# Rounding of the weight blocks for k10 and o0 moved from the GpSimd engine to the scalar engine, and the first norm's side loads issued later

A Trainium2 kernel in raw Bass, reviewed for correctness before it was run.

## The reference

~~~python
import math
import jax, jax.numpy as jnp
from jax import lax
import numpy as np
D_MODEL = 1024
BATCH = 1
SEQ = 512
DEPTH = 2
N_MEM = 256
D_FF = 2816
EPS = 1e-6
ROPE_THETA = 10000.0
GLA_HEADS = 4
GLA_DK = 64
GLA_DV = 128
GLA_RANK = 16
GLA_TAU = 16.0
GLA_CHUNK = 64
GLA_WIDTH = GLA_HEADS * GLA_DV
S5_GROUP = 16
S5_WIDTH = D_MODEL - GLA_WIDTH
S5_GROUPS = S5_WIDTH // S5_GROUP
S5_STATE = 64
S5_DT_MIN = 0.001
S5_DT_MAX = 0.1
ATT_HEADS = 8
ATT_KV_HEADS = 2
ATT_HEAD_DIM = D_MODEL // ATT_HEADS
IDX_HEADS = 8
IDX_DIM = 64
TOPK_MAX = 256
Q_BLOCK = 128
XA_HEADS = 4
XA_HEAD_DIM = D_MODEL // XA_HEADS
N_EVEN = (DEPTH + 1) // 2
N_ODD = DEPTH // 2
EV_SIZES = (GLA_HEADS * GLA_DK, GLA_HEADS * GLA_DK, GLA_WIDTH, GLA_WIDTH, GLA_RANK, S5_WIDTH)
OD_SIZES = (ATT_HEADS * ATT_HEAD_DIM, ATT_KV_HEADS * ATT_HEAD_DIM, ATT_KV_HEADS * ATT_HEAD_DIM,
            IDX_HEADS * IDX_DIM, IDX_DIM, IDX_HEADS)
EV_IN = sum(EV_SIZES)
OD_IN = sum(OD_SIZES)
kernel_name = "hybrid_gla_s5_dsa_macaron_memxattn"
def _splits(sizes):
    out, acc = [], 0
    for s in sizes[:-1]:
        acc += s
        out.append(acc)
    return out
def rmsnorm(x, g):
    xf = x.astype(jnp.float32)
    y = xf * lax.rsqrt(jnp.mean(xf * xf, axis=-1, keepdims=True) + EPS)
    return (y * g.astype(jnp.float32)).astype(x.dtype)
def rope_tables(positions, dim):
    inv = ROPE_THETA ** (-jnp.arange(0, dim, 2, dtype=jnp.float32) / dim)
    ang = positions.astype(jnp.float32)[..., None] * inv
    cos = jnp.cos(ang)
    sin = jnp.sin(ang)
    return jnp.concatenate([cos, cos], -1), jnp.concatenate([sin, sin], -1)
def apply_rope(x, cos, sin):
    xf = x.astype(jnp.float32)
    half = xf.shape[-1] // 2
    rot = jnp.concatenate([-xf[..., half:], xf[..., :half]], -1)
    return (xf * cos[:, :, None, :] + rot * sin[:, :, None, :]).astype(x.dtype)
def swiglu(h, w_gate, w_up, w_down):
    return (jax.nn.silu(h @ w_gate) * (h @ w_up)) @ w_down
def gla_mixer(q, k, v, r, a_low, w_a2, b_a, g_norm):
    f32 = jnp.float32
    Bsz, L, _ = q.shape
    C = GLA_CHUNK
    N = L // C
    log_a = jax.nn.log_sigmoid((a_low @ w_a2 + b_a).astype(f32)) / GLA_TAU
    def chunks(t, d):
        return t.reshape(Bsz, N, C, GLA_HEADS, d)
    qc = chunks(q.astype(f32), GLA_DK) * GLA_DK ** -0.5
    kc = chunks(k.astype(f32), GLA_DK)
    vc = chunks(v.astype(f32), GLA_DV)
    bc = jnp.cumsum(chunks(log_a, GLA_DK), axis=2)
    b_last = bc[:, :, -1]
    q_dec = qc * jnp.exp(bc)
    k_inv = kc * jnp.exp(-bc)
    k_end = kc * jnp.exp(b_last[:, :, None] - bc)
    causal = jnp.tril(jnp.ones((C, C), dtype=bool))
    scores = jnp.where(causal, jnp.einsum('bnihd,bnjhd->bnhij', q_dec, k_inv), 0.0)
    o_intra = jnp.einsum('bnhij,bnjhe->bnihe', scores, vc)
    dS = jnp.einsum('bnjhd,bnjhe->nbhde', k_end, vc)
    decay = jnp.exp(b_last).transpose(1, 0, 2, 3)
    def step(S, inp):
        dec, ds = inp
        return dec[..., None] * S + ds, S
    S0 = jnp.zeros((Bsz, GLA_HEADS, GLA_DK, GLA_DV), f32)
    _, S_prev = lax.scan(step, S0, (decay, dS))
    o_inter = jnp.einsum('bnihd,nbhde->bnihe', q_dec, S_prev)
    o = (o_intra + o_inter).reshape(Bsz, L, GLA_HEADS, GLA_DV)
    o = o * lax.rsqrt(jnp.mean(o * o, axis=-1, keepdims=True) + EPS) * g_norm.astype(f32)
    o = o.reshape(Bsz, L, GLA_WIDTH) * jax.nn.silu(r.astype(f32))
    return o.astype(q.dtype)
def s5_mixer(u, lam_re, lam_im, log_dt, B_re, B_im, C_re, C_im, D, w_glu, b_glu):
    f32 = jnp.float32
    Bsz, L, _ = u.shape
    uf = u.astype(f32).reshape(Bsz, L, S5_GROUPS, S5_GROUP)
    lr = jnp.minimum(lam_re.astype(f32), -1e-4)
    li = lam_im.astype(f32)
    dt = jnp.exp(log_dt.astype(f32))[:, None]
    mag = jnp.exp(lr * dt)
    ab_re = mag * jnp.cos(li * dt)
    ab_im = mag * jnp.sin(li * dt)
    den = lr * lr + li * li
    nr = ab_re - 1.0
    f_re = (nr * lr + ab_im * li) / den
    f_im = (ab_im * lr - nr * li) / den
    Br = B_re.astype(f32)
    Bi = B_im.astype(f32)
    bb_re = f_re[..., None] * Br - f_im[..., None] * Bi
    bb_im = f_re[..., None] * Bi + f_im[..., None] * Br
    bu_re = jnp.einsum('gpc,blgc->blgp', bb_re, uf)
    bu_im = jnp.einsum('gpc,blgc->blgp', bb_im, uf)
    a_re = jnp.broadcast_to(ab_re, bu_re.shape)
    a_im = jnp.broadcast_to(ab_im, bu_im.shape)
    def combine(e1, e2):
        a1r, a1i, b1r, b1i = e1
        a2r, a2i, b2r, b2i = e2
        return (a1r * a2r - a1i * a2i,
                a1r * a2i + a1i * a2r,
                a2r * b1r - a2i * b1i + b2r,
                a2r * b1i + a2i * b1r + b2i)
    _, _, xr, xi = lax.associative_scan(combine, (a_re, a_im, bu_re, bu_im), axis=1)
    y = (jnp.einsum('gcp,blgp->blgc', C_re.astype(f32), xr)
         - jnp.einsum('gcp,blgp->blgc', C_im.astype(f32), xi)
         + D.astype(f32) * uf)
    y = jax.nn.gelu(y.reshape(Bsz, L, S5_WIDTH))
    y = y * jax.nn.sigmoid(y @ w_glu.astype(f32) + b_glu.astype(f32))
    return y.astype(u.dtype)
def dsa_mixer(hn, w_in, w_out, cos_a, sin_a, cos_i, sin_i):
    f32 = jnp.float32
    Bsz, L, _ = hn.shape
    q, k, v, qi, ki, wi = jnp.split(hn @ w_in, _splits(OD_SIZES), axis=-1)
    q = apply_rope(q.reshape(Bsz, L, ATT_HEADS, ATT_HEAD_DIM), cos_a, sin_a) * ATT_HEAD_DIM ** -0.5
    k = apply_rope(k.reshape(Bsz, L, ATT_KV_HEADS, ATT_HEAD_DIM), cos_a, sin_a)
    v = v.reshape(Bsz, L, ATT_KV_HEADS, ATT_HEAD_DIM)
    qi = apply_rope(qi.reshape(Bsz, L, IDX_HEADS, IDX_DIM), cos_i, sin_i)
    ki = apply_rope(ki.reshape(Bsz, L, 1, IDX_DIM), cos_i, sin_i)[:, :, 0]
    wi = wi * (IDX_HEADS ** -0.5 * IDX_DIM ** -0.5)
    topk = min(TOPK_MAX, L // 4)
    nb = L // Q_BLOCK
    group = ATT_HEADS // ATT_KV_HEADS
    def to_blocks(t):
        return t.reshape(Bsz, nb, Q_BLOCK, *t.shape[2:]).swapaxes(0, 1)
    qpos = jnp.arange(L, dtype=jnp.int32).reshape(nb, Q_BLOCK)
    kpos = jnp.arange(L, dtype=jnp.int32)
    bidx = jnp.arange(Bsz)[:, None, None]
    def block(args):
        qb, qib, wib, tq = args
        logits = jnp.einsum('bqhd,bsd->bqhs', qib, ki)
        score = jnp.einsum('bqhs,bqh->bqs', jax.nn.relu(logits).astype(f32), wib.astype(f32))
        score = jnp.where(kpos[None, None, :] <= tq[None, :, None], score, -jnp.inf)
        _, idx = lax.top_k(score, topk)
        valid = idx <= tq[None, :, None]
        k_sel = k[bidx, idx]
        v_sel = v[bidx, idx]
        qg = qb.reshape(Bsz, Q_BLOCK, ATT_KV_HEADS, group, ATT_HEAD_DIM)
        s = jnp.einsum('bqkgd,bqnkd->bqkgn', qg, k_sel).astype(f32)
        s = jnp.where(valid[:, :, None, None, :], s, -jnp.inf)
        p = jax.nn.softmax(s, axis=-1).astype(v.dtype)
        o = jnp.einsum('bqkgn,bqnkd->bqkgd', p, v_sel)
        return o.reshape(Bsz, Q_BLOCK, ATT_HEADS * ATT_HEAD_DIM)
    out = lax.map(block, (to_blocks(q), to_blocks(qi), to_blocks(wi), qpos))
    out = out.swapaxes(0, 1).reshape(Bsz, L, ATT_HEADS * ATT_HEAD_DIM)
    return out @ w_out
def cross_attn(hn, mem_n, wq, wk, wv, wo):
    Bsz, L, _ = hn.shape
    M = mem_n.shape[1]
    q = (hn @ wq).reshape(Bsz, L, XA_HEADS, XA_HEAD_DIM) * XA_HEAD_DIM ** -0.5
    k = (mem_n @ wk).reshape(Bsz, M, XA_HEADS, XA_HEAD_DIM)
    v = (mem_n @ wv).reshape(Bsz, M, XA_HEADS, XA_HEAD_DIM)
    s = jnp.einsum('bqhd,bmhd->bhqm', q, k).astype(jnp.float32)
    p = jax.nn.softmax(s, axis=-1).astype(hn.dtype)
    o = jnp.einsum('bhqm,bmhd->bqhd', p, v).reshape(Bsz, L, XA_HEADS * XA_HEAD_DIM)
    return o @ wo
def setup_inputs(seed: int = 0) -> dict:
    key = jax.random.key(seed)
    ks = iter(jax.random.split(key, 48))
    f32 = jnp.float32
    def w(shape, fan_in):
        return jax.random.normal(next(ks), shape, f32) * fan_in ** -0.5
    def gain(shape):
        return 1.0 + 0.02 * jax.random.normal(next(ks), shape, f32)
    def small(shape, s=0.01):
        return s * jax.random.normal(next(ks), shape, f32)
    x = jax.random.normal(next(ks), (BATCH, SEQ, D_MODEL), f32)
    mem = jax.random.normal(next(ks), (BATCH, N_MEM, D_MODEL), f32)
    offset = jax.random.randint(next(ks), (BATCH, 1), 0, 1024, dtype=jnp.int32)
    positions = offset + jnp.arange(SEQ, dtype=jnp.int32)[None, :]
    n_idx = jnp.arange(S5_STATE, dtype=f32)
    lam_re = -0.5 + small((N_EVEN, S5_GROUPS, S5_STATE))
    lam_im = math.pi * n_idx + small((N_EVEN, S5_GROUPS, S5_STATE))
    log_dt = jax.random.uniform(next(ks), (N_EVEN, S5_GROUPS), f32,
                                math.log(S5_DT_MIN), math.log(S5_DT_MAX))
    return {
        "x": x,
        "mem": mem,
        "positions": positions,
        "ffn1_norm": gain((DEPTH, D_MODEL)),
        "ffn1_w_gate": w((DEPTH, D_MODEL, D_FF), D_MODEL),
        "ffn1_w_up": w((DEPTH, D_MODEL, D_FF), D_MODEL),
        "ffn1_w_down": w((DEPTH, D_FF, D_MODEL), D_FF),
        "mix_norm": gain((DEPTH, D_MODEL)),
        "ev_w_in": w((N_EVEN, D_MODEL, EV_IN), D_MODEL),
        "ev_w_out": w((N_EVEN, GLA_WIDTH + S5_WIDTH, D_MODEL), GLA_WIDTH + S5_WIDTH),
        "gla_w_alpha": w((N_EVEN, GLA_RANK, GLA_HEADS * GLA_DK), GLA_RANK),
        "gla_b_alpha": small((N_EVEN, GLA_HEADS * GLA_DK), 0.1),
        "gla_norm": gain((N_EVEN, GLA_DV)),
        "s5_lambda_re": lam_re,
        "s5_lambda_im": lam_im,
        "s5_log_dt": log_dt,
        "s5_B_re": w((N_EVEN, S5_GROUPS, S5_STATE, S5_GROUP), 2 * S5_GROUP),
        "s5_B_im": w((N_EVEN, S5_GROUPS, S5_STATE, S5_GROUP), 2 * S5_GROUP),
        "s5_C_re": 0.5 * jax.random.normal(next(ks), (N_EVEN, S5_GROUPS, S5_GROUP, S5_STATE), f32),
        "s5_C_im": 0.5 * jax.random.normal(next(ks), (N_EVEN, S5_GROUPS, S5_GROUP, S5_STATE), f32),
        "s5_D": jax.random.normal(next(ks), (N_EVEN, S5_GROUPS, S5_GROUP), f32),
        "s5_w_glu": w((N_EVEN, S5_WIDTH, S5_WIDTH), S5_WIDTH),
        "s5_b_glu": small((N_EVEN, S5_WIDTH)),
        "od_w_in": w((N_ODD, D_MODEL, OD_IN), D_MODEL),
        "od_w_out": w((N_ODD, ATT_HEADS * ATT_HEAD_DIM, D_MODEL), ATT_HEADS * ATT_HEAD_DIM),
        "xa_norm": gain((DEPTH, D_MODEL)),
        "mem_norm": gain((D_MODEL,)),
        "xa_wq": w((DEPTH, D_MODEL, D_MODEL), D_MODEL),
        "xa_wk": w((DEPTH, D_MODEL, D_MODEL), D_MODEL),
        "xa_wv": w((DEPTH, D_MODEL, D_MODEL), D_MODEL),
        "xa_wo": w((DEPTH, D_MODEL, D_MODEL), D_MODEL),
        "ffn2_norm": gain((DEPTH, D_MODEL)),
        "ffn2_w_gate": w((DEPTH, D_MODEL, D_FF), D_MODEL),
        "ffn2_w_up": w((DEPTH, D_MODEL, D_FF), D_MODEL),
        "ffn2_w_down": w((DEPTH, D_FF, D_MODEL), D_FF),
        "final_norm": gain((D_MODEL,)),
    }
def reference(x, mem, positions, ffn1_norm, ffn1_w_gate, ffn1_w_up, ffn1_w_down, mix_norm,
              ev_w_in, ev_w_out, gla_w_alpha, gla_b_alpha, gla_norm, s5_lambda_re, s5_lambda_im,
              s5_log_dt, s5_B_re, s5_B_im, s5_C_re, s5_C_im, s5_D, s5_w_glu, s5_b_glu,
              od_w_in, od_w_out, xa_norm, mem_norm, xa_wq, xa_wk, xa_wv, xa_wo,
              ffn2_norm, ffn2_w_gate, ffn2_w_up, ffn2_w_down, final_norm):
    cos_a, sin_a = rope_tables(positions, ATT_HEAD_DIM)
    cos_i, sin_i = rope_tables(positions, IDX_DIM)
    mem_n = rmsnorm(mem, mem_norm)
    h = x
    for layer in range(DEPTH):
        h = h + 0.5 * swiglu(rmsnorm(h, ffn1_norm[layer]),
                             ffn1_w_gate[layer], ffn1_w_up[layer], ffn1_w_down[layer])
        hn = rmsnorm(h, mix_norm[layer])
        if layer % 2 == 0:
            e = layer // 2
            q, k, v, r, a_low, u = jnp.split(hn @ ev_w_in[e], _splits(EV_SIZES), axis=-1)
            o_gla = gla_mixer(q, k, v, r, a_low, gla_w_alpha[e], gla_b_alpha[e], gla_norm[e])
            o_s5 = s5_mixer(u, s5_lambda_re[e], s5_lambda_im[e], s5_log_dt[e], s5_B_re[e],
                            s5_B_im[e], s5_C_re[e], s5_C_im[e], s5_D[e], s5_w_glu[e], s5_b_glu[e])
            mix = jnp.concatenate([o_gla, o_s5], axis=-1) @ ev_w_out[e]
        else:
            o = layer // 2
            mix = dsa_mixer(hn, od_w_in[o], od_w_out[o], cos_a, sin_a, cos_i, sin_i)
        h = h + mix
        h = h + cross_attn(rmsnorm(h, xa_norm[layer]), mem_n,
                           xa_wq[layer], xa_wk[layer], xa_wv[layer], xa_wo[layer])
        h = h + 0.5 * swiglu(rmsnorm(h, ffn2_norm[layer]),
                             ffn2_w_gate[layer], ffn2_w_up[layer], ffn2_w_down[layer])
    return rmsnorm(h, final_norm)
_drawn_inputs = setup_inputs
def setup_inputs(seed=0):
    import zlib
    import numpy as np
    out = dict(_drawn_inputs(seed))
    spreads = {}
    factors = {'ffn1_norm': 3.173,
     'gla_norm': 4.651,
     's5_lambda_re': 8.0,
     's5_b_glu': 8.0,
     'xa_norm': 8.0,
     'mem_norm': 7.716,
     'ffn2_norm': 4.174,
     'final_norm': 2.946}
    for name, (base, spread) in spreads.items():
        noise = np.random.default_rng([zlib.crc32(name.encode()), seed]).standard_normal(out[name].shape)
        drawn = base * np.exp(spread * noise) if base else spread * noise
        out[name] = __import__('jax').numpy.asarray(drawn.astype(out[name].dtype))
    for name, factor in factors.items():
        out[name] = (out[name] * factor).astype(out[name].dtype)
    return out
~~~

## The kernel before

This version passed the check below.

Parts that the change does not touch are left out, as marked.

~~~python
from contextlib import ExitStack
import numpy as np
import concourse.bass as bass
from concourse import mybir
F32 = mybir.dt.float32
F32R = mybir.dt.float32r
I32 = mybir.dt.int32
ALU = mybir.AluOpType
ACT = mybir.ActivationFunctionType
AX = mybir.AxisListType
P = 128
T = 512
D = 1024
KC = D // P
MEM = 256
FF = 2816
FC = FF // P
EPS = 1e-6
BLK = 1024
HALF = BLK // 2
MAGIC = 12582912.0
TWO_PI_BELOW = 6.2831845
PI_BELOW = 3.1415925
TWO_PI_1, TWO_PI_2, TWO_PI_3 = 6.28125, 0.0019350051879882812, 3.0199159819e-07
GLA_HEADS, GLA_DK, GLA_DV, GLA_CHUNK, GLA_TAU = 4, 64, 128, 64, 16.0
NCH = T // GLA_CHUNK
S5_TILES = 16
STRIDE = 4
NK = T // STRIDE
IN_BANKS = [4, 5, 6, 7]
OUT_BANK = 1
EV_BANKS = [2, 3, 0]
QB = T // P
TOPK = 128
IDX_HEADS, IDX_DIM = 8, 64
ATT_HEADS, ATT_DIM = 8, 128
XA_HEADS, XA_DIM = 4, 256
MASKED = -1.0e30
TAKEN = -3.0e38
XS_BANKS = [0, 6]
XO_BANKS = [(2, 4), (2, 4), (0, 1), (6, 7)]
FFN_BLOCKS = 3 * FC
FFN_AT = [0, 125, 191, 315]
EV_AT, EV_TILES = 66, 13
EV_V_AT = 79
RANK = 16
GLA_ORDER = (["k0", "g0", "g1"] + [f"k{t}" for t in range(1, 11)]
             + [name for t in range(5) for name in (f"o{t}", f"k{11 + t}")] + ["o5", "o6", "o7"])
GLA_AT = {name: EV_V_AT + 4 + i for i, name in enumerate(GLA_ORDER)}
def kv_block(l, t):
    if l:
        return OD_AT + OD_TILES + 3 + t
    return GLA_AT[f"k{t}"]
def od_block(u):
    return OD_AT + 3 + u
def od_bank(u):
    return [1, 0][u] if u < 2 else BANKS[u % 4 - 2]
def out_block(o, t):
    return OUT_AT[o] + t if o else GLA_AT[f"o{t}"]
OUT_AT = [None, 117, 291, 307]
XQ_AT = [109, 299]
LONE = XQ_AT[0] - 1
OD_AT, OD_TILES = 257, 15
OD_V_KS = [range(0, 3), range(3, 6), range(6, 8)]
N_BLOCKS = 381
BANKS = [2, 4, 3, 5]
DOWN_BANKS = [0, 2, 4, 3, 5, 6, 7, 1]
DOWN_FIRST = [5, 6, 7, 0, 1, 2, 3, 4]
SSQ_BANK = 0
MEAN_BANK, Y_BANKS = 3, (1, 7)
Y_POOL = (6, 7)
RCOL_BANK = [6, 7]
GLU_BANKS = [0, 1, 0, 1]
OUT_CHUNKS = [(1, k) for k in range(4, 8)] + [(0, k) for k in range(4)]
EV_V_BANKS = [2, 3, 0, 4]
GO_BANKS = [2, 4, 6, 7]
def kv_bank(l, t):
    if l:
        return 1
    return [5, 3][t % 2] if t < 8 else [5, 6, 7, 6][(t - 8) // 2]
# ... lines 81 to 87 left out
TAP_BANKS = [1, 0, 1]
WARM = 11
X_PIECES = [0, 1, 2, 3, 4, 6]
NORM_TO = [0, 1, 1, 1, 0, 1, 1, 1]
FFN_NORM = [0, 3, 4, 7]
CONSTANTS_AT, TABLES_AT = [0, 2, 3, 4, 5], 6
OUT_NORM = [2, 3, 6, 7]
XQ_BASE, OD_BASE = [13, 36], 21
PAIRS = FFN_AT + XQ_AT + [EV_AT, OD_AT]
_SPLITS = [("n0", 8), ("h0", FC), ("n1", 8), ("y", 4), ("glu", 4), ("gla", 4), ("n2", 8), ("xa0", 8),
           ("n3", 8), ("h1", FC), ("n4", 8), ("h2", FC), ("n5", 8), ("att", 8), ("n6", 8), ("xa1", 8),
           ("n7", 8), ("h3", FC)]
BEFORE = {name: sum(n for _, n in _SPLITS[:i]) for i, (name, _) in enumerate(_SPLITS)}
X_LO_NORM = [BEFORE[f"n{i}"] for i in range(8)]
X_LO_HID = [BEFORE[f"h{i}"] for i in range(4)]
X_LO_GLA, X_LO_Y, X_LO_GLU, X_LO_ATT = (BEFORE[i] for i in ("gla", "y", "glu", "att"))
X_LO_XA = [BEFORE["xa0"], BEFORE["xa1"]]
OD_ORDER = [14, 10, 11, 12, 13] + list(range(10))
LOGITS = [(qb, hd + e) for qb, hd in ((3, 0), (2, 0), (3, 2), (2, 2), (3, 4), (2, 4), (3, 6), (2, 6),
                                      (1, 0), (1, 2), (1, 4), (1, 6)) for e in range(2)]
LOGIT_TILES = range(3, 9)
LOGIT_CHUNKS = (1, 5)
WI = IDX_HEADS
UNITS = [(g, qb) for qb in (0, 3, 2, 1) for g in range(2)]
FILL_BEHIND = (0, 1, 2, 3, 6)
UNIT_TR = [sum(qb + 1 for _, qb in UNITS[:i + 1]) for i in range(len(UNITS))]
V_GAIN = 0
V_MEMG = 72
V_GLAN = 80
V_BALPHA = 81
V_D = 83
V_BGLU = 87
V_LRE, V_LIM, V_LDT = 91, 107, 123
V_INVA, V_INVI = 139, 140
V_SIGNA, V_SIGNI = 141, 142
NV = 143
C_MAG, C_PH, C_PL = [16 * i for i in range(3)]
L_POW, G_POW = 0, 6
A_TIME = FC * T
A_MEM = 27 * T
ARENA = 31 * T
A_V = EV_TILES * T
A_TAU, A_BLOCKS = A_V, A_V + 3 * T
A_ROT = A_V + 4 * T
A_BIN = [23 * T, 29 * T, 27 * T, 21 * T]
A_CRAW, A_BRAW = 23 * T, 25 * T
A_CMASK, A_WAL = 29 * T, A_BLOCKS + P
A_BC = A_V + 4 * T
A_KINV = A_BC + 2 * T
A_KENDT = A_KINV + 2 * T
A_S = A_KENDT + 2 * T
A_O = A_S + 4 * T
A_ODV = OD_TILES * T
A_SC = A_ODV + 2 * T
A_TAB = FC * T
A_POS = A_TAB + 4 * T
A_P = A_TAB + 4 * T
A_P1 = A_TAB
A_PT = 10 * T
A_XP = 8 * T
A_XPT = A_XP + 4 * T
def build_trunk(nc, xT, memT, pos, vecs, w_alpha, s5b, s5bt, s5c, blocks, mats, mask, rows, stream, out):
    with ExitStack() as ctx:
        def sb(name, shape, dt=F32):
            return ctx.enter_context(nc.sbuf_tensor(name, shape, dt))
        sems = {}
        def S(name):
            if name not in sems:
                sems[name] = ctx.enter_context(nc.semaphore(name))
            return sems[name]
        ps = ctx.enter_context(nc.psum_tensor("ps", [P, 8, T], F32))
        h = sb("h", [P, KC, T])
        X = [sb(f"x{i}", [P, KC, 2, T], F32R) for i in range(2)]
        W = sb("w_split", [P, 2, 2, BLK], F32R)
# ... lines 162 to 180 left out
        s5_tables = nc.dram_tensor("s5_tables", (4, P, 2 * T), F32, kind="Internal").ap()
# ... lines 182 to 185 left out
        KT = kv[:, 0:4 * T].rearrange("p (n m) -> p n m", m=MEM)
        VM = kv[:, 4 * T:8 * T].rearrange("p (t d) -> p t d", t=2)
# ... lines 188 to 220 left out
        def _(sp):
            def load(b, s, half):
                c = slice(half * HALF, (half + 1) * HALF)
                src = stream[b] if isinstance(b, int) else stream[bass.ds(b, 1)].rearrange("a p n -> p (a n)")
                sp.dma_start(raw[:, s, c], src[:, c]).then_inc(S(f"raw{s}{'ab'[half]}"), 16)
            def reload(b, s, half):
                sp.wait_ge(split_ready if half else S("half_split"), b - 1)
                load(b, s, half)
            def piece(b, half, q):
                c = quarter(half, q)
                sp.dma_start(raw[:, b, c], stream[b][:, c]).then_inc(
                    S(f"raw{b}{'ab'[half]}") if q else S(f"piece{b}{'ab'[half]}"), 16)
            def tokens(at, n):
                sp.dma_start(h[:, at:at + n, :], xT[:, at:at + n, :]).then_inc(S(f"x_in{at}"), 16)
            tokens(0, 1)
            piece(1, 0, 0)
            tokens(1, 1)
            tokens(2, 1)
            piece(0, 1, 0)
            piece(1, 1, 0)
            tokens(3, 1)
            piece(0, 1, 1)
            piece(1, 1, 1)
            tokens(4, 2)
            tokens(6, 2)
            with sp.Fori(1, LONE // 2) as i:
                for e in range(2):
                    for half in range(2):
                        reload(i * 2 + e, e, half)
            for half in range(2):
                reload(LONE, 0, half)
            with sp.Fori(LONE // 2, N_BLOCKS // 2) as i:
                for e in range(2):
                    for half in range(2):
                        reload(i * 2 + (e + 1), 1 - e, half)
            for i, k in enumerate(Y_POOL):
                sp.wait_ge(S("y_pool"), i + 1)
                sp.dma_start(out[:, k, :], h[:, k, :]).then_inc(S("out_done"), 16)
        @block.gpsimd
        def _(pool):
            def split(b, half):
                s, c = b % 2, slice(half * HALF, (half + 1) * HALF)
                pool.wait_ge(S(f"raw{s}{'ab'[half]}"), 16 * (b // 2 + 1))
                if b >= 2:
                    pool.wait_ge(S("block_done") if half else S("half_done"), b - 1)
                pool.tensor_scalar(W[:, s, 0, c], raw[:, s, c], 1.0, 0.0, ALU.mult, ALU.add
                                   ).then_inc(S(f"w_hi{'ab'[half]}"), 1)
                pool.wait_ge(S(f"w_hi{'ab'[half]}"), b + 1)
                lo, hi, x = W[:, s, 1, c], W[:, s, 0, c], raw[:, s, c]
                if b == EV_AT + 4:
                    lo, hi, x = (by_rank(a)[:, :, i * RANK:(i + 1) * RANK] for a, i in ((hi, 1), (hi, 0), (x, 0)))
                pool.tensor_tensor(lo, x, hi.bitcast(F32), ALU.subtract
                                   ).then_inc(split_ready if half else S("half_split"), 1)
            def by_rank(x):
                return x.rearrange("p (k j) -> p k j", j=P)
            def split_piece(b, half, q):
                c, name = quarter(half, q), "ab"[half]
                pool.wait_ge(S(f"raw{b}{name}") if q else S(f"piece{b}{name}"), 16)
                if q:
                    pool.wait_ge(S("quarter"), 2 * half + b + 1)
                pool.tensor_scalar(W[:, b, 0, c], raw[:, b, c], 1.0, 0.0, ALU.mult, ALU.add
                                   ).then_inc(S(f"w_hi{name}") if q else S("quarter_hi"), 1)
                pool.wait_ge(*((S(f"w_hi{name}"), b + 1) if q else (S("quarter_hi"), 2 * half + b + 1)))
                pool.tensor_tensor(W[:, b, 1, c], raw[:, b, c], W[:, b, 0, c].bitcast(F32), ALU.subtract
                                   ).then_inc((split_ready if half else S("half_split")) if q else S("quarter"), 1)
            for half in range(2):
                for q in range(2):
                    for b in range(2):
                        split_piece(b, half, q)
            b = 2
            while b < N_BLOCKS:
                n = 2 if b in PAIRS else 1
                for half in range(2):
                    for e in range(n):
                        split(b + e, half)
                b += n
            pool.wait_ge(S("y_rows"), 1)
            for k in Y_POOL:
                pool.tensor_tensor(h[:, k, :], h[:, k, :], tu[:, 0, :], ALU.mult).then_inc(S("y_pool"), 1)
        @block.tensor
        def _(pe):
# ... lines 302 to 345 left out
            def tile(b, t, x, free=None, beside=None):
# ... lines 347 to 350 left out
                for k in range(KC):
                    if k == KC // 2:
                        m.then_inc(S("half_done"), 1)
                        pe.wait_ge(split_ready, b + 1)
                    if beside is not None:
                        beside(k)
                    m = tile_k(bank, slot, x, k, k == 0, k == KC - 1)
                m.then_inc(S("block_done"), 1)
            def project(n, at, nt, x, free_sem, free_base, per, waits0, waits1, between=None, beside=None):
                if n:
# ... lines 361 to 363 left out
                for k in range(KC):
# ... lines 365 to 380 left out
                    for t in range(min(2, nt)):
# ... lines 382 to 386 left out
                        if k == KC // 2 - 1:
                            m.then_inc(S("half_done"), 1)
                        if k == KC - 1:
                            m.then_inc(S("block_done"), 1)
                if beside is not None:
                    beside(0)
# ... lines 393 to 415 left out
            def ffn(f):
# ... lines 417 to 429 left out
                def down(b, slot, d4, lo, first):
                    pe.wait_ge(S("half_split"), b + 1)
                    pe.wait_ge(S("x_lo"), lo)
                    for i, nn in enumerate(DOWN_FIRST if first else range(8)):
                        if i == 4:
                            m.then_inc(S("half_done"), 1)
                            pe.wait_ge(split_ready, b + 1)
                        if first and nn == 0:
# ... lines 438 to 440 left out
                        m = down_k(slot, d4, b, nn, first, False)
                    m.then_inc(S("block_done"), 1)
                lo0 = X_LO_HID[f]
                for d in range(4):
# ... lines 445 to 450 left out
                for nn in range(8):
# ... lines 452 to 454 left out
                    if nn in (3, 4):
                        m.then_inc(S("half_done"), 1)
                    if nn == 7:
                        m.then_inc(S("block_done"), 1)
                    m = down_k((dn + 21) % 2, 1, 0, nn, False, True)
                    m.then_inc(S("down_out") if nn < 7 else S("block_done"), 1)
            def out_proj(o, chunks, lo, n_prev_free, beside=None):
                n = OUT_NORM[o]
                for s, v in n_prev_free:
                    pe.wait_ge(s, v)
                for t in range(8):
# ... lines 466 to 471 left out
                    for k in range(KC):
                        if k == KC // 2:
                            m.then_inc(S("half_done"), 1)
                            pe.wait_ge(split_ready, b + 1)
                        if t == 0:
# ... lines 477 to 479 left out
                        m = mm3(ps[:, BANKS[t % 4], :], W[:, b % 2, 0, c], W[:, b % 2, 1, c],
                                X[xi][:, xk, 0, :], X[xi][:, xk, 1, :], k == 0, k == KC - 1)
                    m.then_inc(S("block_done"), 1)
                    if beside is not None:
                        beside(t)
            def memory_norm(l):
                pe.wait_ge(S("msq_added"), 8 * l + 8)
                pe.matmul(ps[:, 1, 0:MEM], ones[:], std[:, MEM:T], start=True, stop=True).then_inc(S("mssq_done"), 1)
            def kv_tile(l, t, beside=None):
                b = kv_block(l, t)
# ... lines 490 to 495 left out
                if t < 8:
                    for k in range(KC):
                        if k == KC // 2:
                            m.then_inc(S("half_done"), 1)
                            pe.wait_ge(split_ready, b + 1)
                        c = slice(k * P, (k + 1) * P)
# ... lines 502 to 505 left out
                else:
                    q = t % 2
                    for kk in range(4):
                        if kk == 2:
                            m.then_inc(S("half_done"), 1)
                            pe.wait_ge(split_ready, b + 1)
                        k = 4 * q + kk
                        wc = slice(kk * MEM, (kk + 1) * MEM)
                        for mt in range(2):
                            mc = slice(mt * P, (mt + 1) * P)
                            m = mm3(ps[:, kv_bank(l, t), mt * MEM:(mt + 1) * MEM],
                                    memX[:, k, 0, mc], memX[:, k, 1, mc],
                                    W[:, b % 2, 0, wc], W[:, b % 2, 1, wc], k == 0 and mt == 0, k == 7 and mt == 1)
                m.then_inc(S("block_done"), 1)
            def values(at, q, width, banks, between=None):
                per = BLK // width
                b = at + q
                pe.wait_ge(S("half_split"), b + 1)
                for kk in range(per):
                    if kk == per // 2:
                        m.then_inc(S("half_done"), 1)
                        if between is not None:
                            between()
                        pe.wait_ge(split_ready, b + 1)
                    k = q * per + kk
                    for tt in range(4):
                        tc = slice(tt * P, (tt + 1) * P)
                        wc = slice(kk * width, (kk + 1) * width)
                        m = mm3(ps[:, banks[tt], 0:width], X[1][:, k, 0, tc], X[1][:, k, 1, tc],
                                W[:, b % 2, 0, wc], W[:, b % 2, 1, wc], k == 0, k == 7)
                m.then_inc(S("block_done"), 1)
            def rstd_columns(l):
                pe.wait_ge(S("rstd_ready"), [2, 6][l])
# ... lines 539 to 637 left out
            def s5_weights(i):
                pe.wait_ge(S("h_ready"), 8)
                pe.wait_ge(S("s5_mul"), 14)
                if i == 0:
                    pe.wait_ge(S("mat_in"), 16)
                else:
                    pe.wait_ge(S("s5_w"), 2 * i)
# ... lines 645 to 701 left out
            def glu(half):
                b = GLA_AT[f"g{half}"]
                for n in (2 * half, 2 * half + 1):
# ... lines 705 to 709 left out
                    for k in range(4):
# ... lines 711 to 713 left out
                        m = mm3(ps[:, GLU_BANKS[n], :], W[:, b % 2, 0, c], W[:, b % 2, 1, c],
                                X[0][:, k, 0, :], X[0][:, k, 1, :], k == 0, k == 3)
                    m.then_inc(S("half_done") if n % 2 == 0 else S("block_done"), 1)
            def od_values():
                for q, ks in enumerate(OD_V_KS):
                    b = OD_AT + q
                    pe.wait_ge(S("half_split"), b + 1)
                    for kk, k in enumerate(ks):
# ... lines 722 to 732 left out
                        if k == ks[0] if q == 2 else kk == 1:
                            m.then_inc(S("half_done"), 1)
                    m.then_inc(S("block_done"), 1)
            def logit_pair(j):
                qb, first = LOGITS[2 * j]
# ... lines 738 to 879 left out
            def rank_tile():
# ... lines 881 to 883 left out
                for k in range(KC):
                    if k == KC // 2:
                        m.then_inc(S("half_done"), 1)
                        pe.wait_ge(split_ready, b + 1)
                    w = W[:, b % 2, 0, k * P:k * P + 2 * RANK]
                    for s in range(2):
                        m = pe.matmul(ps[0:2 * RANK, EV_BANKS[0], :], w, X[1][:, k, s, :],
                                      start=(k == 0 and s == 0), stop=(k == KC - 1 and s == 1))
                m.then_inc(S("block_done"), 1)
            def ev_tile(t):
                free = t - 2
# ... lines 895 to 951 left out
        def _(act):
            def hi(dst, src, count, **kw):
                act.activation(dst, src, ACT.Copy, **kw).then_inc(S("x_hi"), 1)
            def norm(n, between=None):
                to = NORM_TO[n] if n < 8 else None
# ... lines 957 to 960 left out
                    for k in range(KC):
                        if k in X_PIECES:
                            act.wait_ge(S(f"x_in{k}"), 16)
                        hi(X[to][:, k, 0, :], h[:, k, :], 0, scale=gain(0, k))
                    for k in range(KC):
                        act.activation(area(k * T) if k else ps[:, SSQ_BANK, :], h[:, k, :], ACT.Square
                                       ).then_inc(S("sq_ready"), 1)
                if n == 8:
                    act.activation(tiny[:, 0, 0:1], epsc[:, 0:1], ACT.Sqrt)
                for k in range(KC if n else 0):
                    if between is not None:
                        between(k)
                    act.wait_ge(S("h_ready"), 8 * (n - 1) + k + 1)
                    if to is not None:
                        if n in (1, 4, 5) and k >= 4:
                            f = {1: 0, 4: 1, 5: 2}[n]
                            act.wait_ge(S("block_done"), FFN_AT[f] + FFN_BLOCKS - (2 if k < 6 else 0))
                        if n in (2, 6) and k >= 4:
                            act.wait_ge(S("half_done") if n == 2 else S("block_done"), out_block(n // 2 - 1, 7) + 1)
                        hi(X[to][:, k, 0, :], h[:, k, :], 0, scale=gain(n, k))
                    act.wait_ge(S("sq_added"), 8 * n + k - 1)
                    if n == 8 and k == KC - 1:
                        for e in range(2):
                            act.wait_ge(S("h_ready"), 8 * (n - 1) + k + 1 + e)
                            c = slice(e * T // 2, (e + 1) * T // 2)
                            act.activation(sq[:, k % 2, c], h[:, k, c], ACT.Square).then_inc(S("sq_ready"), 1)
                        continue
                    act.activation(sq[:, k % 2, :], h[:, k, :], ACT.Square).then_inc(S("sq_ready"), 1)
                if n == 0:
                    act.wait_ge(S("eps_set"), 2)
                    act.dma_start(area(A_MEM, 4 * T).rearrange("p (k m) -> p k m", m=MEM), memT
                                  ).then_inc(S("mem_in0"), 16)
                    act.dma_start(area(A_TIME), rows[0:1, :].to_broadcast([P, T])).then_inc(S("time_in"), 16)
                    act.dma_start(mat[:], mats).then_inc(S("mat_in"), 16)
                    act.dma_start(msk[:], mask).then_inc(S("msk_in"), 16)
                if 0 < n < 8:
                    act.wait_ge(S("sq_added"), 8 * n + 8)
                    act.activation(X[1 - to][:, 0, 0, :], ps[:, SSQ_BANK, :], ACT.Copy).then_inc(S("ssq_hi"), 1)
                if n == 8:
                    act.activation(h[:, Y_POOL[0], :], h[:, Y_POOL[0], :], ACT.Copy, scale=gain(8, Y_POOL[0]))
                act.wait_ge(S("ssq_done"), n + 1)
                if n >= 1:
                    act.wait_ge(S("rstd_ready"), n)
                if n == 8:
                    act.activation(std[:, 0:4], ps[:, MEAN_BANK:MEAN_BANK + 4, 0], ACT.Sqrt, bias=epsc[:, 0:1]
                                   ).then_inc(S("std_ready"), 1)
                    act.activation(h[:, Y_POOL[1], :], h[:, Y_POOL[1], :], ACT.Copy, scale=gain(8, Y_POOL[1]))
                    act.wait_ge(S("rstd_rows"), 2)
                    act.activation(tu[:, 0, :], ps[:, Y_BANKS[1], :], ACT.Copy).then_inc(S("y_rows"), 1)
                    return
                act.activation(std[:], ps[:, SSQ_BANK, :], ACT.Sqrt, bias=epsc[:, 0:1]
                               ).then_inc(S("std_ready"), 1)
            def ffn(f, beside=None, behind=None):
                at, xo = FFN_AT[f], 1 - NORM_TO[FFN_NORM[f]]
                def silu(i, s):
                    act.wait_ge(S("gate_ready"), i * 2 + (FC * f + s + 1))
                    act.activation(sg[:, s, :], tg[:, s, :], ACT.Silu).then_inc(S("silu"), 1)
                def table(q):
                    sl = q % 2
                    m, c, sn = kv[:, 4 * sl * T:(4 * sl + 1) * T], kv[:, (4 * sl + 2) * T:(4 * sl + 3) * T], \
                        kv[:, (4 * sl + 3) * T:(4 * sl + 4) * T]
                    act.wait_ge(S("s5_turn"), q + 1)
                    if q >= 2:
                        act.wait_ge(S(f"tab_out{sl}"), 16)
                    act.activation(sn, m, ACT.Sin, scale=TWO_PI_BELOW).then_inc(S("s5_sin"), 1)
                    act.wait_ge(S("s5_sin"), q + 1)
                    act.activation(m, m, ACT.Abs).then_inc(S("s5_abs"), 1)
                    act.wait_ge(S("s5_abs"), q + 1)
                    act.activation(c, m, ACT.Sin, scale=-TWO_PI_BELOW, bias=epsc[:, 1:2]).then_inc(S("s5_cos"), 1)
                    act.wait_ge(S("s5_cos"), q + 1)
                    act.dma_start(s5_tables[q], kv[:, (4 * sl + 2) * T:(4 * sl + 4) * T]).then_inc(S(f"tab_out{sl}"), 16)
                last = FC // 2 - 1
                if f == 0:
                    act.dma_start(area(A_CRAW, 2 * T), s5c.rearrange("p c j o -> p (c j o)")).then_inc(S("s5c_in"), 16)
                    act.dma_start(area(A_BRAW, 2 * T), s5bt.rearrange("p c j o -> p (c j o)")).then_inc(S("b_raw"), 16)
                    for i in range(last):
                        for s in range(2):
                            silu(i, s)
                        if i == 0:
                            memory_squares(0)
                        if i == 1:
                            memory(0)
                        if i == CONSTANTS_AT[2]:
# ... lines 1044 to 1070 left out
                def part(d, d4, used):
                    if used is not None:
                        act.wait_ge(S("block_done"), used)
                    ch = [6, 7, 4, 5][d4]
                    act.activation(X[xo][:, ch:ch + 1, 0, :], hid[:, d, :], ACT.Copy).then_inc(S("x_hi"), 1)
                for d in range(4):
                    act.wait_ge(S("hid_done"), FC * f + d + 1)
# ... lines 1078 to 1090 left out
            def memory_squares(l):
                m = area(A_MEM, 4 * T).rearrange("p (k m) -> p k m", m=MEM)
                act.wait_ge(S(f"mem_in{l}"), 16)
                for k in range(KC):
                    if k >= 2:
                        act.wait_ge(S("msq_added"), 8 * l + k - 1)
                    act.activation(sq[:, k % 2, 0:MEM], m[:, k, :], ACT.Square).then_inc(S("msq_ready"), 1)
            def memory(l):
                act.wait_ge(S("mssq_done"), l + 1)
# ... lines 1100 to 1102 left out
            def memory_split(l):
                m = area(A_MEM, 4 * T).rearrange("p (k m) -> p k m", m=MEM)
                act.wait_ge(S("mem_n"), 8 * l + 8)
                act.wait_ge(S("block_done"), FFN_AT[2 * l] + 2 * FC)
                for k in range(KC):
                    act.activation(memX[:, k, 0, :], m[:, k, :], ACT.Copy).then_inc(S("mem_hi"), 1)
            def kv_out(l, t):
                act.wait_ge(S("block_done"), kv_block(l, t) + 1)
                if t < 8:
                    act.activation(KT[:, t, :], ps[:, kv_bank(l, t), 0:MEM], ACT.Copy
# ... lines 1113 to 1142 left out
            def gla():
# ... lines 1144 to 1151 left out
                    act.wait_ge(S("gms_mm"), hd + 1)
                    if hd >= 1:
                        act.wait_ge(S("grstd"), hd)
                    act.activation(std[:], ps[:, hd % 2, :], ACT.Sqrt, bias=epsc[:, 0:1], scale=float(KC)
                                   ).then_inc(S("gstd"), 1)
                kv(0)
                act.wait_ge(S("kend_tr"), 1)
                for p in range(2):
                    act.activation(kend_t[:, :, p, :], ps[:, 6 + p, :].rearrange("p (t f) -> p t f", t=4), ACT.Copy
                                   ).then_inc(S("kend_t"), 1)
                glu()
                kv(1)
                kv(2)
                glu_split()
                square(0)
                square(1)
                kv(3)
                kv(4)
                root(0)
                root(1)
                kv(5)
                square(2)
                square(3)
                kv(6)
                gla_hi(0)
                root(2)
                gla_hi(1)
                kv(7)
                root(3)
                gla_hi(2)
                kv(9)
                gla_hi(3)
            def gla_hi(hd):
                act.wait_ge(S("gla_o"), hd + 1)
                hi(X[0][:, hd, 0, :], area(A_O + hd * T), 0)
            def s5_constants():
                act.wait_ge(S("th_ready"), 1)
                act.activation(tiny[:, 6, :], tiny[:, 5, :], ACT.Abs).then_inc(S("th_abs"), 1)
                act.activation(tiny[:, 8, :], tiny[:, 5, :], ACT.Sin).then_inc(S("th_trig"), 1)
                act.wait_ge(S("th_abs"), 1)
                act.activation(tiny[:, 7, :], tiny[:, 6, :], ACT.Sin, scale=-1.0, bias=epsc[:, 1:2]
                               ).then_inc(S("th_trig"), 1)
            def s5_load(q):
                if q >= 2:
                    act.wait_ge(S("s5_x"), 2 * (q - 1))
                act.dma_start(area(A_ROT + (q % 2) * 2 * T, 2 * T), s5_tables[q]).then_inc(S(f"s5_tab{q % 2}"), 16)
            def s5_begin():
                for s in range(2):
                    act.wait_ge(S(f"tab_out{s}"), 32)
                act.wait_ge(S("x_lo"), X_LO_HID[0] + FC)
                act.dma_start(area(A_BIN[3], 2 * T), s5b.rearrange("p c q s -> p (c q s)")).then_inc(S("s5b_in"), 16)
                act.dma_start(block_mask, blocks).then_inc(S("blocks_in"), 16)
                for e in range(2):
                    act.dma_start(wal[e * RANK:(e + 1) * RANK, :], w_alpha).then_inc(S("wal_in"), 16)
                for q in range(2):
                    s5_load(q)
            def s5_weights():
                for i in range(3):
                    act.wait_ge(S("s5_tr"), i + 1)
                    for c in range(2):
                        act.activation(b_in(i, c), ps[:, 6 + c, :], ACT.Copy).then_inc(S("s5_w"), 1)
            def s5_gelu(q):
                act.wait_ge(S("s5_y"), q + 1)
# ... lines 1215 to 1217 left out
            def s5():
# ... lines 1219 to 1222 left out
                act.wait_ge(S("s5_in_mm"), 4)
                act.dma_start(chunk_mask, rows[1:2, :].to_broadcast([P, T])).then_inc(S("cmask_in"), 16)
                gla_log()
                s5_gelu(2)
# ... lines 1227 to 1230 left out
                act.wait_ge(S("s5_out_mm"), 4)
                act.wait_ge(S("block_done"), EV_V_AT + 4)
                act.wait_ge(S("rcol_ready"), 1)
                for tt in range(4):
                    act.activation(val[:, tt, :], ps[:, EV_V_BANKS[tt], :], ACT.Copy,
                                   scale=col[:, 16 + tt:17 + tt]).then_inc(S("gla_v"), 1)
            def glu():
                for n in range(4):
                    act.wait_ge(S("half_done") if n % 2 == 0 else S("block_done"), GLA_AT[f"g{n // 2}"] + 1)
                    if n >= 2:
                        act.wait_ge(S("glu_o"), n - 1)
# ... lines 1242 to 1254 left out
            def swap(u):
                i, b = u, od_bank(u)
                n = 64 if OD_ORDER[u] < 10 else 32
                act.wait_ge(S("block_done"), od_block(u) + 1)
                if i >= 2:
                    act.wait_ge(S("rope_done"), i - 1)
# ... lines 1261 to 1266 left out
            def odd_inputs():
# ... lines 1268 to 1272 left out
                for u in range(OD_TILES):
# ... lines 1274 to 1279 left out
                    if u == 0:
                        act.wait_ge(S("rcol_ready"), 2)
                        for tt in range(4):
                            act.wait_ge(S("wi_ready"), tt + 1)
                            act.activation(od_val[:, tt, :], ps[:, BANKS[tt], 0:2 * P],
                                           ACT.Copy, scale=col[:, 16 + tt:17 + tt]).then_inc(S("od_v"), 1)
            def attention(fill):
                def rows_of_unit(i):
# ... lines 1288 to 1303 left out
                def copy(i, kc):
                    nt = UNIT_TR[i] - UNITS[i][1] - 1 + kc
                    act.wait_ge(S("att_tr"), nt + 1)
                    if i >= 1 and kc == 0:
                        act.wait_ge(S("att_o"), i)
                    act.activation(area(A_PT + kc * T), ps[:, 6 + nt % 2, :], ACT.Copy).then_inc(S("att_t"), 1)
                act.activation(tiny[:, 0, 0:1], epsc[:, 0:1], ACT.Exp)
                fill(2)
# ... lines 1312 to 1334 left out
            def cross(l):
# ... lines 1336 to 1344 left out
                def copies(hd):
                    for mc in range(2):
                        act.wait_ge(S("xa_tr"), 8 * l + 2 * hd + mc + 1)
                        act.activation(split_p(hd, mc, 0), ps[:, BANKS[2 + mc], :], ACT.Copy).then_inc(S("xa_t"), 1)
                def value(hd):
                    if hd == 2:
                        act.wait_ge(S("block_done"), XQ_AT[l] + 8)
                    act.activation(split_v(hd, 0), value_of(hd), ACT.Copy).then_inc(S("xv_hi"), 1)
                def upper(hd):
                    for dc in range(2):
                        act.wait_ge(S("xa_o"), 8 * l + 2 * hd + dc + 1)
                        hi(X[0][:, 2 * hd + dc, 0, :], ps[:, XO_BANKS[hd][dc], :], 0)
                act.wait_ge(S("block_done"), out_block(2 * l, 7) + 1)
                value(0)
                value(1)
# ... lines 1360 to 1379 left out
            def piece(b, q):
                c = quarter(0, q)
                act.dma_start(raw[:, b, c], stream[b][:, c]).then_inc(S(f"raw{b}a") if q else S(f"piece{b}a"), 16)
            piece(0, 0)
            act.dma_start(vec[:], vecs).then_inc(S("vec_in"), 16)
# ... lines 1385 to 1394 left out
            norm(3)
            act.dma_start(area(A_POS + T).bitcast(I32), pos.to_broadcast([P, T])).then_inc(S("pos_in"), 16)
            ffn(1)
            act.dma_start(area(A_MEM, 4 * T).rearrange("p (k m) -> p k m", m=MEM), memT).then_inc(S("mem_in1"), 16)
            norm(4)
            ffn(2, lambda: memory_split(1))
# ... lines 1401 to 1414 left out
        def _(dve):
# ... lines 1416 to 1423 left out
            def norm(n, factor, mm_sem, mm_base, banks):
# ... lines 1425 to 1449 left out
                else:
                    for k in range(KC):
                        if mm_sem is not None and k < 7:
                            dve.wait_ge(mm_sem, mm_base[0] + k + 1)
                        elif mm_sem is not None:
                            dve.wait_ge(S("block_done"), mm_base[1])
                        else:
                            dve.wait_ge(S("block_done"), out_block(mm_base[1], k) + 1)
                        if n == 8 and k == KC - 1:
                            for e in range(2):
# ... lines 1460 to 1491 left out
            def ffn(f, beside=None, behind=None):
                at, xo = FFN_AT[f], 1 - NORM_TO[FFN_NORM[f]]
                def gate(i, s):
                    dve.wait_ge(S("block_done"), i * 4 + (at + 2 * s + 1))
                    dve.tensor_tensor(tg[:, s, :], ps[:, BANKS[2 * s], :], rstd[:], ALU.mult
                                      ).then_inc(S("gate_ready"), 1)
                    dve.wait_ge(S("block_done"), i * 4 + (at + 2 * s + 2))
                    dve.tensor_tensor(tu[:, s, :], ps[:, BANKS[2 * s + 1], :], rstd[:], ALU.mult
                                      ).then_inc(S("up_ready"), 1)
# ... lines 1501 to 1572 left out
            def ev_out(t):
                dve.wait_ge(S("block_done"), EV_AT + t + 1)
                if t < 4:
                    dve.tensor_tensor(by_offset(Pt[t]), ps[:, BANKS[t], :].rearrange("p (k s) -> p k s", s=STRIDE),
# ... lines 1577 to 1582 left out
            def tile_out(at, t):
                dve.wait_ge(S("block_done"), at + t + 1)
                dve.tensor_tensor(Pt[t], ps[:, BANKS[t % 4], :], rstd[:], ALU.mult).then_inc(S("proj_out"), 1)
            def rstd_columns(l):
# ... lines 1587 to 1601 left out
            def memory(l):
                m = area(A_MEM, 4 * T).rearrange("p (k m) -> p k m", m=MEM)
                dve.wait_ge(S("mstd"), l + 1)
                dve.reciprocal(std[:, MEM:T], std[:, 0:MEM]).then_inc(S("mrstd"), 1)
                dve.wait_ge(S("mrstd"), l + 1)
                for k in range(KC):
# ... lines 1608 to 1693 left out
            def turns(q):
                if q == 0:
                    dve.wait_ge(S("time_in"), 16)
                time = area(A_TIME).rearrange("p (j k) -> p j k", j=4)
                ph = sc5[:, C_PH + 4 * q:C_PH + 4 * q + 4].unsqueeze(2).to_broadcast([P, 4, NK])
# ... lines 1699 to 2217 left out
def kernel(**inputs):
# ... lines 2219 to 2222 left out
    for name, a in lay_out(inputs).items():
        a = np.ascontiguousarray(a)
        arrays[f"in_{name}"] = a
        args.append(nc.dram_tensor(f"in_{name}", a.shape, mybir.dt.from_np(a.dtype), kind="ExternalInput").ap())
    args.append(nc.dram_tensor("out_0", (P, KC, T), F32, kind="ExternalOutput").ap())
# ... lines 2228 to 2232 left out
~~~

## The change

The GpSimd engine makes both the rounded high part and the low residue of every streamed weight block, and it falls behind in the stretch around the last GLA heads. The change gives the high part of two blocks, k10 and o0, to the scalar engine, which has spare time between its `kv` copies there. GpSimd then only subtracts for those blocks, using the same `w_hi` counts as before. In the first norm, the loads of the memory, the time row, `mat` and `msk` are issued after the Sqrt, so that they no longer delay it.

~~~diff
--- before.py
+++ after.py
@@ -46,8 +46,9 @@
 RANK = 16
 GLA_ORDER = (["k0", "g0", "g1"] + [f"k{t}" for t in range(1, 11)]
              + [name for t in range(5) for name in (f"o{t}", f"k{11 + t}")] + ["o5", "o6", "o7"])
 GLA_AT = {name: EV_V_AT + 4 + i for i, name in enumerate(GLA_ORDER)}
+HIGH_ON_ACT = (GLA_AT["k10"], GLA_AT["o0"])
 def kv_block(l, t):
     if l:
         return OD_AT + OD_TILES + 3 + t
     return GLA_AT[f"k{t}"]
@@ -262,10 +263,11 @@
                 s, c = b % 2, slice(half * HALF, (half + 1) * HALF)
                 pool.wait_ge(S(f"raw{s}{'ab'[half]}"), 16 * (b // 2 + 1))
                 if b >= 2:
                     pool.wait_ge(S("block_done") if half else S("half_done"), b - 1)
-                pool.tensor_scalar(W[:, s, 0, c], raw[:, s, c], 1.0, 0.0, ALU.mult, ALU.add
-                                   ).then_inc(S(f"w_hi{'ab'[half]}"), 1)
+                if b not in HIGH_ON_ACT:
+                    pool.tensor_scalar(W[:, s, 0, c], raw[:, s, c], 1.0, 0.0, ALU.mult, ALU.add
+                                       ).then_inc(S(f"w_hi{'ab'[half]}"), 1)
                 pool.wait_ge(S(f"w_hi{'ab'[half]}"), b + 1)
                 lo, hi, x = W[:, s, 1, c], W[:, s, 0, c], raw[:, s, c]
                 if b == EV_AT + 4:
                     lo, hi, x = (by_rank(a)[:, :, i * RANK:(i + 1) * RANK] for a, i in ((hi, 1), (hi, 0), (x, 0)))
@@ -987,13 +989,8 @@
                         continue
                     act.activation(sq[:, k % 2, :], h[:, k, :], ACT.Square).then_inc(S("sq_ready"), 1)
                 if n == 0:
                     act.wait_ge(S("eps_set"), 2)
-                    act.dma_start(area(A_MEM, 4 * T).rearrange("p (k m) -> p k m", m=MEM), memT
-                                  ).then_inc(S("mem_in0"), 16)
-                    act.dma_start(area(A_TIME), rows[0:1, :].to_broadcast([P, T])).then_inc(S("time_in"), 16)
-                    act.dma_start(mat[:], mats).then_inc(S("mat_in"), 16)
-                    act.dma_start(msk[:], mask).then_inc(S("msk_in"), 16)
                 if 0 < n < 8:
                     act.wait_ge(S("sq_added"), 8 * n + 8)
                     act.activation(X[1 - to][:, 0, 0, :], ps[:, SSQ_BANK, :], ACT.Copy).then_inc(S("ssq_hi"), 1)
                 if n == 8:
@@ -1009,8 +1006,14 @@
                     act.activation(tu[:, 0, :], ps[:, Y_BANKS[1], :], ACT.Copy).then_inc(S("y_rows"), 1)
                     return
                 act.activation(std[:], ps[:, SSQ_BANK, :], ACT.Sqrt, bias=epsc[:, 0:1]
                                ).then_inc(S("std_ready"), 1)
+                if n == 0:
+                    act.dma_start(area(A_MEM, 4 * T).rearrange("p (k m) -> p k m", m=MEM), memT
+                                  ).then_inc(S("mem_in0"), 16)
+                    act.dma_start(area(A_TIME), rows[0:1, :].to_broadcast([P, T])).then_inc(S("time_in"), 16)
+                    act.dma_start(mat[:], mats).then_inc(S("mat_in"), 16)
+                    act.dma_start(msk[:], mask).then_inc(S("msk_in"), 16)
             def ffn(f, beside=None, behind=None):
                 at, xo = FFN_AT[f], 1 - NORM_TO[FFN_NORM[f]]
                 def silu(i, s):
                     act.wait_ge(S("gate_ready"), i * 2 + (FC * f + s + 1))
@@ -1178,10 +1181,19 @@
                 gla_hi(1)
                 kv(7)
                 root(3)
                 gla_hi(2)
+                weights_high(GLA_AT["k10"])
                 kv(9)
+                weights_high(GLA_AT["o0"])
                 gla_hi(3)
+            def weights_high(b):
+                s = b % 2
+                for half in range(2):
+                    c = slice(half * HALF, (half + 1) * HALF)
+                    act.wait_ge(S(f"raw{s}{'ab'[half]}"), 16 * (b // 2 + 1))
+                    act.wait_ge(S("block_done") if half else S("half_done"), b - 1)
+                    act.activation(W[:, s, 0, c], raw[:, s, c], ACT.Copy).then_inc(S(f"w_hi{'ab'[half]}"), 1)
             def gla_hi(hd):
                 act.wait_ge(S("gla_o"), hd + 1)
                 hi(X[0][:, hd, 0, :], area(A_O + hd * T), 0)
             def s5_constants():
~~~

## The check

The check is the build for the chip, then a run in the instruction-level simulator with its race detector on. The run must end, and the outputs must be finite and agree with the reference within bounds. The ways it can end:

A. it passes
B. a data race: two accesses to the same memory (SBUF, PSUM or DRAM) that nothing orders, a PSUM bank conflict among them
C. a semaphore race: a wait that different increments can meet, or an increment or clear that is not ordered with a wait and can change what the wait sees
D. deadlock or hang: instructions wait on each other for ever, whether the build finds the cycle, the simulator stops, or the run times out
E. NaN or inf turns up in an output or on the way
F. wrong values: finite, but they differ from the reference by more than the check allows
G. a read of memory that was never written or still holds another tile's data, or an access out of bounds
H. the build refuses the kernel: no space, an operand or instruction that the hardware rules do not allow, or a check of the builder such as low-precision accumulation
I. the chip stops the program with an error

## The review, before the run

**Block numbers.** `GLA_AT` starts at 83, so k7=92, k8=93, k9=94, k10=95 and o0=96. `HIGH_ON_ACT` is therefore (95, 96).

**W slots (safe).** Act writes `W[:, 1, 0, c]` for block 95 after `half_done`/`block_done` >= 94, when PE has finished that half of block 93. PE had itself waited for `half_split`/`split_ready` >= 94, so Pool's subtraction of block 93 is also over. Block 96 in slot 0 follows the same way with 95.

**raw (safe).** `16 * (b // 2 + 1)` is 768 for block 95 and 784 for block 96, which matches one increment of 16 per block and half in each slot. SP overwrites block 95's raw half only after `half_split`/`split_ready` >= 96. Pool reaches that only once `w_hi` is 96, so Act's read is over.

**w_hi (doubtful).** Pool used to be the only engine raising `w_hia` and `w_hib`. Its wait `pool.wait_ge(S(f"w_hi{'ab'[half]}"), b + 1)` could only be met by its own preceding `tensor_scalar`. Now Act raises the same semaphores.

- After block 93, `w_hia` is 94. For block 94 Pool issues its `tensor_scalar` (+1) and waits for 95.
- Act's +1 for block 95 needs raw block 95, which SP loads after `half_split` >= 94, and `half_done` >= 94. Both follow from block 93's first half having been split and multiplied.
- PE raises that `half_done` before it waits for block 93's second half. Pool may still be on 93b, with 94a not begun.
- So Act's increment for 95 and Pool's for 94 are unordered. Either can take `w_hia` from 94 to 95 and meet Pool's wait for block 94.
- Half b has the same hole. `block_done` >= 94 implies `split_ready` >= 94, which says nothing about 94b.

If Act's increment comes first, Pool's subtraction for 94 may read high parts still being written. The Trainium skill's "GPSIMD Engine Reference" says consecutive Pool instructions are not a barrier between the cores, so this wait carries a real dependency.

**Can earlier Act work supply the order?** Act passes `kv(7)` (block 92 done), `root(3)` (`gms_mm` >= 4) and `gla_hi(2)` (`gla_o` >= 3) before `weights_high(GLA_AT["k10"])`. These would close the gap only if PE issued the fourth `gms_mm` after its `split_ready` wait in k9. That code is not shown. However, `kv_tile` has no `beside` call in its `t >= 8` branch, and Act takes `root(3)` before `kv(9)`. That points to a place around k7 or k8. The only visible ordering through block 94 is `kv(9)`, which comes after `weights_high` for 95.

**Block 96 and later (safe).** `kv(9)` waits for `block_done` >= 95, so PE has used all of block 94. Act's increments for 95 and 96 come in program order. Pool raises `w_hi` for 97 only after waiting for 97 counts, which include Act's for 96.

**Deadlock.** At 95 Act waits only for k8 to finish, and k8 needs bank 5 freed by `kv(6)`, which is earlier on Act. At 96 it waits for k9, which Pool splits unaided. k10 and o0 wait on Pool, then on Act, which is already past those points. No cycle is visible.

**Moved loads.** `memory_squares(0)` waits for `mem_in0` in `ffn(0)`, later on Act. The visible users of `time_in` and `mat_in` keep their waits. The norm's squares fill areas T to 8T, clear of 22T and 27T to 31T. The Sqrt needs only `ssq_done` and `eps_set`, so moving the loads behind it adds no visible cycle.

**Numerics.** An Act Copy from F32 into an F32R tile is how `hi` already makes the high parts of X. The residue is taken from the value actually stored. The by-rank block is 70, which is not affected.

**Least trusted place:** the shared `w_hi` count between block 94 on Pool and block 95 on Act. An unordered pair of increments around an exact-count wait is what a semaphore race check looks for, even if simulated timing happens to be kind.

Chances: A 16%, B 8%, C 70%, D 3%, E 0.5%, F 1%, G 0.5%, H 0.5%, I 0.5%.

Forecast: C

## The result

The version failed with a semaphore race.

~~~text
SemaphoreRace: Activation (I-11045) increments semaphore 120:w_hia from 95 to 96 and is not ordered after Pool (I-1107)'s wait for it >= 95, which can be met by Pool (I-1105) (incremented it to 95) and also by this update: on hardware the wait may pass after either.
~~~

## The repair

A later version passed the same check. Against the failing version:

~~~diff
--- before.py
+++ after.py
@@ -261,19 +261,22 @@
         def _(pool):
             def split(b, half):
                 s, c = b % 2, slice(half * HALF, (half + 1) * HALF)
                 pool.wait_ge(S(f"raw{s}{'ab'[half]}"), 16 * (b // 2 + 1))
                 if b >= 2:
                     pool.wait_ge(S("block_done") if half else S("half_done"), b - 1)
                 if b not in HIGH_ON_ACT:
                     pool.tensor_scalar(W[:, s, 0, c], raw[:, s, c], 1.0, 0.0, ALU.mult, ALU.add
                                        ).then_inc(S(f"w_hi{'ab'[half]}"), 1)
-                pool.wait_ge(S(f"w_hi{'ab'[half]}"), b + 1)
+                if b in HIGH_ON_ACT:
+                    pool.wait_ge(S("act_high"), 2 * HIGH_ON_ACT.index(b) + half + 1)
+                else:
+                    pool.wait_ge(S(f"w_hi{'ab'[half]}"), b + 1 - sum(x < b for x in HIGH_ON_ACT))
                 lo, hi, x = W[:, s, 1, c], W[:, s, 0, c], raw[:, s, c]
                 if b == EV_AT + 4:
                     lo, hi, x = (by_rank(a)[:, :, i * RANK:(i + 1) * RANK] for a, i in ((hi, 1), (hi, 0), (x, 0)))
                 pool.tensor_tensor(lo, x, hi.bitcast(F32), ALU.subtract
                                    ).then_inc(split_ready if half else S("half_split"), 1)
             def by_rank(x):
                 return x.rearrange("p (k j) -> p k j", j=P)
             def split_piece(b, half, q):
                 c, name = quarter(half, q), "ab"[half]
@@ -1186,19 +1189,19 @@
                 kv(9)
                 weights_high(GLA_AT["o0"])
                 gla_hi(3)
             def weights_high(b):
                 s = b % 2
                 for half in range(2):
                     c = slice(half * HALF, (half + 1) * HALF)
                     act.wait_ge(S(f"raw{s}{'ab'[half]}"), 16 * (b // 2 + 1))
                     act.wait_ge(S("block_done") if half else S("half_done"), b - 1)
-                    act.activation(W[:, s, 0, c], raw[:, s, c], ACT.Copy).then_inc(S(f"w_hi{'ab'[half]}"), 1)
+                    act.activation(W[:, s, 0, c], raw[:, s, c], ACT.Copy).then_inc(S("act_high"), 1)
             def gla_hi(hd):
                 act.wait_ge(S("gla_o"), hd + 1)
                 hi(X[0][:, hd, 0, :], area(A_O + hd * T), 0)
             def s5_constants():
                 act.wait_ge(S("th_ready"), 1)
                 act.activation(tiny[:, 6, :], tiny[:, 5, :], ACT.Abs).then_inc(S("th_abs"), 1)
                 act.activation(tiny[:, 8, :], tiny[:, 5, :], ACT.Sin).then_inc(S("th_trig"), 1)
                 act.wait_ge(S("th_abs"), 1)
                 act.activation(tiny[:, 7, :], tiny[:, 6, :], ACT.Sin, scale=-1.0, bias=epsc[:, 1:2]
~~~

## Which parts matter

Each of these was run through the same check:

- only the part of the repair at lines 270 to 270 (from `pool.wait_ge(S(f"w_hi{'ab'[half]}"), b + 1)`) of the failing version: failed with a semaphore race, as before
- only the part of the repair at lines 1195 to 1195 (from `act.activation(W[:, s, 0, c], raw[:, s, c], ACT.Copy).then_inc(S(f"w_h`) of the failing version: deadlocked ("DeadlockException: Deadlock detected! / simulate(): machine quiescent with 22 timeline(s) still parked — deadlock: /   core 0 I-11060: parked on SemWait { wait: SyncWait { sync_type: semaphore, id: 138, ant_name: Some("h_ready"), wait_mode: sem_ge_imm, wait_value: Some(9), wait_reg: None }, receive_overhead_ns: 8 }")

## Why

**The fault.** The change gave `w_hia` and `w_hib` a second producer. Pool still waits with `pool.wait_ge(S(f"w_hi{'ab'[half]}"), b + 1)`. For most blocks Pool raises the semaphore in the `tensor_scalar` just before. For k10 and o0 Act raises it in `weights_high`, with `.then_inc(S(f"w_hi{'ab'[half]}"), 1)`.

**The arithmetic.** `GLA_AT` starts at 83, so k8 is block 93, k9 is 94, k10 is 95 and o0 is 96. `HIGH_ON_ACT` is (95, 96). After block 93, `w_hia` stands at 94. For block 94 Pool adds one and waits for 95, so I-1105 is that `tensor_scalar` and I-1107 that wait. Act's increment for the first half of block 95 is the other one that can reach 95.

**What holds Act back.** Before that increment Act waits for raw block 95 and for `half_done` >= 94. SP loads that raw half after `half_split` >= 94. PE raises the `half_done` at the middle of block 93, before its `split_ready` wait for that block. Neither wait says that Pool has passed its `w_hia` wait for block 94.

In the simulated order Pool's increment came first, and Act's then took the count from 95 to 96, as the message says. Act's could equally have come first, and the wait would have passed on it. The message also shows that nothing in the left-out PE code supplied the missing order.

Only block 94's wait is exposed. A count of 96 in one half needs both Pool's increment for 94 and Act's for 95. Act's increments for block 96 come after `kv(9)`, which waits for `block_done` >= 95.

**The repair.** Act now raises its own semaphore, `act_high`. Pool waits on it for the two blocks with `2 * HIGH_ON_ACT.index(b) + half + 1`, which gives 1, 2, 3, 4. That is Act's program order: 95a, 95b, 96a, 96b. For other blocks the wait becomes `b + 1 - sum(x < b for x in HIGH_ON_ACT)`: still 95 for block 94, and 96 for block 97.

`w_hia` and `w_hib` are again raised by Pool alone and `act_high` by Act alone, and Pool passes each `w_hi` wait before its next increment of that semaphore. This is a cure, since no increment from Act can now satisfy a wait meant for Pool's own work.

**Both parts are needed.**

- The Pool waits alone raced as before, because Act still raised `w_hia` and block 94 still waited for 95.
- The Act line alone deadlocked. For block 95 Pool waits for `w_hia` >= 96, and only 95 increments precede that wait. In code order Pool's block 95 comes before o0's block 96. PE's `kv_tile` waits for block 95's `half_split`, which Pool then never raises, and the first out-projection tile comes after it. The parked wait for `h_ready` at 9 equals `8 * (n - 1) + k + 1` with n = 2 and k = 0, a wait in Act's `norm` for a sum behind that tile.

The moved loads in the first norm have no part in the fault, since the repair leaves them where the change put them and passes.

**Not settled.** The tool named only `w_hia`. By the code `w_hib` has the same hole, but no run shows it reported separately. A different repair, in which Act waits for Pool's split of block 94 before raising `w_hi`, is not run.

## On a chip

The early passing of the wait is a matter of timing and could happen on a chip; Pool's subtraction for block 94 would then no longer be held for the high part, and if it read the slot's older contents the low part would be finite but wrong. Whether it would read them is not settled: the Trainium skill's "GPSIMD Engine Reference" describes stale reads of partitions that a different core wrote, while here the copy and the subtraction cover the same partitions. The possible order of increments rests on the code and the tool message.

## The review in hindsight

The review chose the right letter and found the exact pair. The deciding step was "So Act's increment for 95 and Pool's for 94 are unordered. Either can take `w_hia` from 94 to 95 and meet Pool's wait for block 94." It got there by listing what Act waits for and observing that PE raises `half_done` before it waits for block 93's second half. It marked the hidden `gms_mm` placement as open, and the message closed it.

One step is weak: "consecutive Pool instructions are not a barrier between the cores, so this wait carries a real dependency." The cited page concerns partitions written by a different core. `W[:, s, 0, c]` is written and read over the same 128 partitions, so each core reads what it wrote itself. The semaphore race did not need that argument.

## What to carry to other kernels

When work moves from one engine to another, look at every semaphore the old engine raised and waited on itself: a count such as `b + 1` no longer identifies one instruction once another engine's increment that nothing orders after the wait can also reach it. For each increment by the new engine, ask whether it can come before an earlier wait and satisfy it in place of the old engine's own increment; if it can, the shared count races; a semaphore of its own for the new engine is the repair that passed here. Then recount the waits on the old one, because here moving the increments without recounting deadlocked, and recounting without moving them raced.
